# A change to a kernel

A Trainium2 kernel in raw Bass. Each change is traced through the code before it is run; then its result is given, and at the end why.

## The inputs

From the reference program:

~~~python
D_MODEL = 1024
BATCH = 1
SEQ = 2048
DEPTH = 1
CTX_LEN = 256
GRID_W = 64
CONV_WIDTH = 512
HGRN_WIDTH = 512
MIX_WIDTH = CONV_WIDTH + HGRN_WIDTH
HGRN_HEAD_DIM = 128
HGRN_HEADS = HGRN_WIDTH // HGRN_HEAD_DIM
CONV_K = 31
CONV_PAD = (CONV_K - 1) // 2
CHUNK = 64
N_EXPERTS = 16
EXPERT_FF = D_MODEL
CAPACITY_FACTOR = 2
N_MOD = 6
EPS = 1e-6
OFF_CONV_A = 0
OFF_CONV_B = OFF_CONV_A + CONV_WIDTH
OFF_Q = OFF_CONV_B + CONV_WIDTH
OFF_I = OFF_Q + HGRN_WIDTH
OFF_FF = OFF_I + HGRN_WIDTH
OFF_FB = OFF_FF + HGRN_WIDTH
OFF_G = OFF_FB + HGRN_WIDTH
IN_COLS = OFF_G + HGRN_WIDTH
kernel_name = 'hymba_conformer_hgrn2_ecmoe_dit'
_drawn_inputs = setup_inputs
def setup_inputs(seed: int = 0) -> dict:
    key = jax.random.key(seed)
    ks = jax.random.split(key, 21)
    f32 = jnp.float32
    def nrm(k, shape, scale):
        return jax.random.normal(k, shape, f32) * scale
    return {
        'x': nrm(ks[0], (BATCH, SEQ, D_MODEL), 1.0),
        'c': nrm(ks[1], (BATCH, D_MODEL), 1.0),
        'ctx': nrm(ks[2], (BATCH, CTX_LEN, D_MODEL), 1.0),
        'c_ctx': nrm(ks[3], (D_MODEL,), 1.0),
        'ada_w': nrm(ks[4], (DEPTH, D_MODEL, N_MOD * D_MODEL), D_MODEL ** -0.5),
        'ada_b': nrm(ks[5], (DEPTH, N_MOD * D_MODEL), 0.02),
        'norm1_g': 1.0 + nrm(ks[6], (DEPTH, D_MODEL), 0.02),
        'w_in': nrm(ks[7], (DEPTH, D_MODEL, IN_COLS), D_MODEL ** -0.5),
        'conv_taps': nrm(ks[8], (DEPTH, CONV_K, CONV_WIDTH), CONV_K ** -0.5),
        'conv_bias': nrm(ks[9], (DEPTH, CONV_WIDTH), 0.02),
        'conv_ln_g': 1.0 + nrm(ks[10], (DEPTH, CONV_WIDTH), 0.02),
        'conv_ln_b': nrm(ks[11], (DEPTH, CONV_WIDTH), 0.02),
        'hgrn_lb_logits': nrm(ks[12], (DEPTH + 1, 2, HGRN_WIDTH), 0.5),
        'hgrn_norm_g': 1.0 + nrm(ks[13], (DEPTH, HGRN_WIDTH), 0.02),
        'w_out': nrm(ks[14], (DEPTH, MIX_WIDTH, D_MODEL), MIX_WIDTH ** -0.5),
        'norm2_g': 1.0 + nrm(ks[15], (DEPTH, D_MODEL), 0.02),
        'router_w': nrm(ks[16], (DEPTH, D_MODEL, N_EXPERTS), D_MODEL ** -0.5),
        'w_gate': nrm(ks[17], (DEPTH, N_EXPERTS, D_MODEL, EXPERT_FF), D_MODEL ** -0.5),
        'w_up': nrm(ks[18], (DEPTH, N_EXPERTS, D_MODEL, EXPERT_FF), D_MODEL ** -0.5),
        'w_down': nrm(ks[19], (DEPTH, N_EXPERTS, EXPERT_FF, D_MODEL), EXPERT_FF ** -0.5),
        'final_g': 1.0 + nrm(ks[20], (D_MODEL,), 0.02),
    }
def setup_inputs(seed=0):
    import zlib
    import numpy as np
    out = dict(_drawn_inputs(seed))
    spreads = {}
    factors = {'ctx': 6.908,
     'c_ctx': 5.569,
     'norm1_g': 2.703,
     'conv_bias': 16.882,
     'conv_ln_g': 34.736,
     'conv_ln_b': 38.463,
     'hgrn_norm_g': 13.742,
     'final_g': 8.747,
     'norm2_g': 8.0}
    for name, (base, spread) in spreads.items():
        noise = np.random.default_rng([zlib.crc32(name.encode()), seed]).standard_normal(out[name].shape)
        drawn = base * np.exp(spread * noise) if base else spread * noise
        out[name] = __import__('jax').numpy.asarray(drawn.astype(out[name].dtype))
    for name, factor in factors.items():
        out[name] = (out[name] * factor).astype(out[name].dtype)
    return out
~~~

## The kernel

This version passes the check below. Parts that the changes do not touch are left out, as marked.

~~~python
from contextlib import ExitStack
import concourse.bass as bass
from concourse import mybir
F32 = mybir.dt.float32
BF16 = mybir.dt.bfloat16
I32 = mybir.dt.int32
U32 = mybir.dt.uint32
ACT = mybir.ActivationFunctionType
ALU = mybir.AluOpType
AX = mybir.AxisListType
P = 128
D = 1024
KD = D // P
T = 2048
TC = 256
NT = T // P
SEG = 512
# ... lines 18 to 20 left out
HEADS = 4
TAPS = 31
PAD = (TAPS - 1) // 2
GW = 64
GH = T // GW
CH = 32
NE = 16
CAP = 2 * T // NE
EPS = 1e-6
COL_A, COL_B, COL_Q, COL_I, COL_FF, COL_FB, COL_G = [512 * j for j in range(7)]
# ... lines 31 to 40 stand in the diff
        return self.nc.alloc_semaphore(name)
    def sems(self, name, n):
        return [self.sem(f"{name}{i}") for i in range(n)]
def wait(engine, sem, value):
    if not (isinstance(value, int) and value <= 0):
        engine.wait_ge(sem, value)
def peeled(engine, n, one):
# ... lines 48 to 60 stand in the diff
    groups = [(0, 2)] + [(2 + 4 * s, 4) for s in range(NSEG)]
    NQ = len(groups) * KD
    with nc.cleanup_on_exit(), ExitStack() as ctx:
        m = Mem(nc, ctx)
# ... lines 65 to 85 left out
        c_th, c_sil, c_mix, row_out = m.sem("c_th"), m.sem("c_sil"), m.sem("c_mix"), m.sem("row_out")
        mod_ps, mod_sb, modc_ps, modc_sb = m.sem("mod_ps"), m.sem("mod_sb"), m.sem("modc_ps"), m.sem("modc_sb")
        a1_ok, ss_ok, std_ok, rstd_ok, xn_ok = m.sem("a1_ok"), m.sem("ss_ok"), m.sem("std_ok"), m.sem("rstd_ok"), m.sem("xn_ok")
        tp_ps, hi_ok, hf_ok, lod_ok, lop_ok = (m.sem("tp_ps"), m.sem("hi_ok"), m.sem("hf_ok"), m.sem("lod_ok"),
# ... lines 90 to 258 left out
                        last = nc.tensor.transpose(pt[q][:, a * P:(a + 1) * P], modrow[:, j * P:(j + 1) * P], K["ident"][:])
# ... lines 260 to 289 left out
    def __init__(self, m, I):
        self.st = m.sb("wst", [P, 4, KD, P])
        self.loaded = m.sems("cw_in", 4)
        self.src = I["w_in"][0].rearrange("(k p) n -> p k n", p=P)
# ... lines 294 to 297 left out
    def __init__(self, m, I, st):
        self.src = I["w_in"][0].rearrange("(k p) n -> p k n", p=P)
        self.st = st[:, 0:2]
        self.hi = st[:, 2].rearrange("p k n -> p (k n)").bitcast(BF16).rearrange("p (d k n) -> p d k n", d=2, k=KD)
        self.lo = st[:, 3].rearrange("p k n -> p (k n)").bitcast(BF16).rearrange("p (d k n) -> p d k n", d=2, k=KD)
        self.loaded, self.hi_ok, self.lo_ok = m.sems("hw_in", 2), m.sem("hw_hi"), m.sem("hw_lo")
        self.lbr = m.sb("lbr", [P, 2, 2, HEADS])
        self.lbd = m.sb("lbd", [P, 2, HEADS])
        self.gh = m.sb("gh", [P, 2, HEADS])
        self.gb = m.sb("gb", [P, 2, HEADS])
        self.ng = m.sb("ng", [P, HEADS])
        self.par_in, self.lb_ok = m.sem("hpar_in"), m.sem("lb_ok")
# ... lines 310 to 312 left out
def conv_stage(nc, K, I, scr, CW_, GW_):
    SLAB = CW_.SLAB
    JV = 2 + NT
    WITH_U = 3 * NSEG
    WITH_TAPS = 17
    WITH_LN = 5
    KIND = [("v", j) for j in range(JV)] + [(what, r) for what in "qg" for r in range(HEADS * NSEG)]
    LN_JOBS = []
    for n in range(NSEG):
        first = WITH_U + WITH_TAPS + sum(len(x) for x in LN_JOBS)
# ... lines 323 to 333 left out
        whi = m.sb("whi", [P, 8, KD, P], BF16)
        wlo = m.sb("wlo", [P, 8, KD, P], BF16)
# ... lines 336 to 364 left out
        y_ok, yh_ok, t_ok, o_ok, mh_ok, ml_ok = (m.sem("y_ok"), m.sem("yh_ok"), m.sem("t_ok"), m.sem("o_ok"),
                                                 m.sem("mh_ok"), m.sem("ml_ok"))
# ... lines 367 to 660 left out
                        last = nc.tensor.matmul(bank[0:1, :], K["ident"][0:NSEG, r:r + 1], adab[:], start=False, stop=True)
# ... lines 662 to 704 left out
def heads_stage(nc, K, I, scr, GW_):
# ... lines 706 to 708 left out
    BLK = P // CH
    ST = SEG // P
# ... lines 711 to 740 left out
    first, seen = [], set()
    for d, s in UNITS:
        first.append(s not in seen)
        seen.add(s)
    with nc.cleanup_on_exit(), ExitStack() as ctx:
        m = Mem(nc, ctx)
        whi, wlo, wst = GW_.hi, GW_.lo, GW_.st
# ... lines 748 to 754 left out
        KK = m.sb("KK", [P, 2, SEG])
        B = m.sb("B", [P, 2, SEG])
        E = m.sb("E", [P, 2, SEG])
        QI = m.sb("QI", [P, 2, SEG])
        KT = m.sb("KT", [P, 2, SEG])
        AT = m.sb("AT", [P, 2, SEG])
        KX = m.sb("KX", [P, 2, ST * BLK * P])
        S = m.sb("S", [P, 2, ST + 1, P])
        sm = m.sb("sm", [P, 2, ST, SMW])
        se = m.sb("se", [P, 2, ST, SMW])
        lh = m.sb("lh", [P, 2, 2])
# ... lines 766 to 826 left out
        with nc.Block() as block:
# ... lines 828 to 1090 left out
                def constants(h, d):
                    nc.vector.tensor_copy(lh[:, d, 0:1], gh[:, d, bass.ds(h, 1)]).then_inc(hd_ok, 1)
                    nc.vector.tensor_copy(lh[:, d, 1:2], gb[:, d, bass.ds(h, 1)]).then_inc(hd_ok, 1)
# ... lines 1094 to 1174 left out
                def collect(h, i):
                    h, i = at(h, i)
                    s = UNITS[i][1]
                    if s < 0:
                        return
                    sl = oT[:, s * SEG:(s + 1) * SEG]
                    wait(dve, o_ps, X(h, i) + 1)
                    if first[i]:
                        nc.vector.tensor_copy(sl, po[i % 2][:]).then_inc(o_ok, 1)
                    else:
                        j = READ.index(s)
                        wait(dve, o_ok, X(h, i))
                        if j == 0:
                            wait(dve, hml_ok, h * NSEG)
                        nc.vector.tensor_tensor(of[:, j], sl, po[i % 2][:], ALU.add).then_inc(o_ok, 1)
# ... lines 1190 to 1269 left out
            def _(pe):
# ... lines 1271 to 1288 left out
                        last = nc.tensor.transpose(pk[:, t * P:(t + 1) * P], KK[:, p, t * P:(t + 1) * P], K["ident"][:])
# ... lines 1290 to 1346 left out
                def one(h, prev, cur, nxt):
                    for i in range(NU):
# ... lines 1349 to 1359 left out
                        near = there(i + 1, prev, cur, nxt)
# ... lines 1361 to 1373 left out
                for mm in range(2 * ST):
# ... lines 1375 to 1381 stand in the diff
        rw = m.sb("rw", [P, KD, NE])
# ... lines 1383 to 1391 left out
        row32 = m.sb("row", [P, 2, ROWW], I32)
        row = row32[:].bitcast(BF16)
        prob = row32[:, :, D:ROWW].bitcast(F32)
# ... lines 1395 to 1416 stand in the diff
                step(i * 2 + 3, 1, i + 1, (True, True, True))
            step(0, 0, 0, (True, False, False))
            step(1, 1, 0, (True, True, False))
            peeled(engine, NT // 2 - 1, two)
            step(NT, 0, NT // 2, (False, True, True))
# ... lines 1422 to 1424 left out
        with nc.Block() as block:
            @block.sync
            def _(sp):
# ... lines 1428 to 1445 left out
                def two(i):
                    for p in range(2):
# ... lines 1448 to 1453 left out
                        elif not (isinstance(i, int) and i == 0):
                            store_row(t - 1, 1, i - 1)
                peeled(sp, NT // 2 - 1, two)
                store_x1(NT - 2, 0, NT // 2 - 1)
                store_row(NT - 3, 1, NT // 2 - 2)
# ... lines 1459 to 1473 stand in the diff
                    wait(pool, t1_ok[p], n + 1)
                    wait(pool, x1_out[p], n * 16)
# ... lines 1476 to 1516 left out
            def _(dve):
# ... lines 1518 to 1529 left out
                def front(t, p, n):
# ... lines 1531 to 1534 left out
                    wait(dve, tp_ps[p], n)
                    nc.vector.scalar_tensor_tensor(h2[:, p], x1[:, p], st[:, p, 2:3], mrow[:, 1], ALU.mult, ALU.mult)\
                        .then_inc(hn_ok[p], 1)
                    wait(dve, hi_ok[p], n + 1)
                    nc.vector.tensor_tensor(row[:, p, D:2 * D], h2[:, p], row[:, p, 0:D], ALU.subtract).then_inc(lo_ok[p], 1)
                def route(t, p, n):
                    wait(dve, lg_ps[p], n + 1)
                    nc.vector.tensor_reduce(nm[:, p, 0:1], plg, AX.X, ALU.max, negate=True).then_inc(mx_ok[p], 1)
# ... lines 1543 to 1563 stand in the diff
                    start = isinstance(n, int) and n == 0
# ... lines 1565 to 1569 left out
                    for k in range(KD):
# ... lines 1571 to 1576 left out
                        last = nc.tensor.matmul(out, mx[p][:, 1, k, :], whi[:, k, cols], start=False, stop=(k == KD - 1))
                    if c == 1:
                        last.then_inc(out_ps[p], 1)
                def turn(p, n):
                    wait(pe, h2_ok[p], n + 1)
                    wait(pe, tp_ok[1 - p], n + p)
                    for k in range(KD):
                        last = nc.tensor.transpose(ptp[:, k // 4, (k % 4) * P:(k % 4 + 1) * P], h2[:, p, k * P:(k + 1) * P],
                                                   K["ident"][:])
                    last.then_inc(tp_ps[p], 1)
                def logits(p, n):
                    if isinstance(n, int) and n == 0:
                        wait(pe, r_in, 80)
                    wait(pe, tp_ok[p], n + 1)
                    wait(pe, ex_ok[1 - p], n + p)
                    for k in range(KD):
                        last = nc.tensor.matmul(plg, h2T[:, k * P:(k + 1) * P], rw[:, k, :], start=(k == 0),
# ... lines 1594 to 1602 stand in the diff
                    if have[2]:
                        logits(p, n - 1)
                    if have[0]:
                        project(p, n, 1)
                    if have[1]:
# ... lines 1608 to 1611 left out
class ExpertWeights:
# ... lines 1613 to 1618 left out
    def __init__(self, m, I):
        self.mats = [I["w_gate"], I["w_up"], I["w_gate"], I["w_up"], I["w_down"], I["w_down"]]
        self.st = m.sb("mwst", [P, self.NS, KD, self.FH])
        self.hi = m.sb("mwhi", [P, self.NB, KD, self.FH], BF16)
        self.lo = m.sb("mwlo", [P, self.NB, KD, self.FH], BF16)
        self.loaded, self.hi_ok, self.lo_ok = m.sems("mw_in", self.NS), m.sem("mw_hi"), m.sems("mw_lo", self.NS)
    def load(self, sp, e, b):
        src = self.mats[b][0, bass.ds(e, 1), :, :].rearrange("e (k p) n -> p (e k) n", p=P)
        c = self.HALF_OF[b] * self.FH
# ... lines 1628 to 1664 stand in the diff
        pg = [m.ps(f"pg{i}", [P, SEG]) for i in range(2)]
        g_in, gb_in, g_ps, g_sb, g_out = m.sems("gada_in", 2), m.sem("gadab_in"), m.sem("g_ps"), m.sem("g_sb"), m.sem("g_out")
        ada_v = I["ada_w"][0].rearrange("(p k) e -> p k e", k=KD)
        fin, ofs, slo, trp, ve = m.sem("tfin"), m.sem("tofs"), m.sem("tslo"), m.sem("ttrp"), m.sem("tve")
        with nc.Block() as block:
            @block.scalar
            def _(act):
                for r in range(EW.HEAD_START):
                    b, ks = EW.half(r)
                    act.wait_ge(EW.loaded[b], 16)
                    nc.scalar.activation(EW.hi[:, b, ks], EW.st[:, b, ks], ACT.Copy).then_inc(EW.hi_ok, 1)
                for n in range(2):
                    act.wait_ge(g_ps, n + 1)
# ... lines 1678 to 1684 stand in the diff
                        sp.dma_start(gadab[:], I["ada_b"][:, 10 * SEG:12 * SEG].rearrange("a (n e) -> a n e", e=SEG))\
# ... lines 1686 to 1689 left out
                sp.dma_start(scr["modrows"][6:8, :].rearrange("(a n) e -> a n e", a=1), grow[:]).then_inc(g_out, 16)
# ... lines 1691 to 1712 stand in the diff
                    nc.gpsimd.tensor_tensor(EW.lo[:, b, ks], EW.st[:, b, ks], EW.hi[:, b, ks], ALU.subtract)\
                        .then_inc(EW.lo_ok[b], 1)
# ... lines 1715 to 1730 stand in the diff
                                                accum_out=cnt3[:, p, j:j + 1]).then_inc(cnt_ok, 1)
                    dve.wait_ge(tot, b + 1)
                    nc.vector.scalar_tensor_tensor(acc[:, p, 0:3], pc[:, 4 * p:4 * p + 3], float(CAP), cand[:, p],
                                                   ALU.is_ge, ALU.mult).then_inc(a_ok, 1)
                    dve.wait_ge(a_ok, b + 1)
                    nc.vector.tensor_reduce(acc[:, 1 - p, 3:4], acc[:, p], AX.X, ALU.max).then_inc(t_ok, 1)
                thr = acc[:, STEPS % 2, 3:4]
                dve.wait_ge(t_ok, STEPS + 1)
                nc.vector.tensor_scalar(gt[:], pr[:], thr, None, ALU.is_gt, ALU.add, accum_out=cnt[:, 0:1])\
                    .then_inc(fin, 1)
                nc.vector.tensor_scalar(eq[:], pr[:], thr, None, ALU.is_equal, ALU.add, accum_out=cnt[:, 1:2])\
                    .then_inc(fin, 1)
                dve.wait_ge(fin, 2)
# ... lines 1744 to 1780 stand in the diff
                    n, k = divmod(i, KD)
# ... lines 1782 to 1784 left out
                    nc.tensor.matmul(pg[n][0:1, :], K["sil"][:, k:k + 1], gada[:, n, k, :], start=(k == 0), stop=False)
# ... lines 1786 to 1792 stand in the diff
                    nc.tensor.matmul(pc[:, 4 * p:4 * p + 3], same[:], cnt3[:, p], start=True, stop=True).then_inc(tot, 1)
# ... lines 1794 to 1798 left out
                nc.tensor.matmul(pc2[:, 2:3], same[:], cnt[:, 0:1], start=True, stop=True).then_inc(ofs, 1)
                pe.wait_ge(slo, 1)
                for half in range(2):
                    last = nc.tensor.transpose(ptr[:, half, :], slot[:, half * P:(half + 1) * P], K["ident"][:])
                last.then_inc(trp, 1)
def moe_stage(nc, K, I, scr, EW, out):
    NB, NS, HALVES, HEAD_START = EW.NB, EW.NS, EW.HALVES, EW.HEAD_START
    wst, whi, wlo, w_in, w_hi, w_lo = EW.st, EW.hi, EW.lo, EW.loaded, EW.hi_ok, EW.lo_ok
    with nc.cleanup_on_exit(), ExitStack() as ctx:
# ... lines 1808 to 1811 left out
        xhi = m.sb("xhi", [P, KD, CAP], BF16)
        xlo = m.sb("xlo", [P, KD, CAP], BF16)
        thb = m.sb("thb", [P, 2, CAP])
        hb = m.sb("hb", [P, 2, CAP])
        fhi = m.sb("fhi", [P, KD, CAP], BF16)
        flo = m.sb("flo", [P, KD, CAP], BF16)
        ysb = m.sb("ysb", [P, 2, D])
# ... lines 1819 to 1825 stand in the diff
        gate = m.sb("gate", [P, 2])
# ... lines 1827 to 1829 left out
        msq = m.sb("msq", [P, NT + 4])
        rst = m.sb("rst", [P, NT + 2])
        pgu = [m.ps(f"pgu{i}", [P, 2, CAP]) for i in range(2)]
# ... lines 1833 to 1842 stand in the diff
        fg_in, yt_in, yt_sq, yt_sd, yt_rs, yt_ok, yt_out = (m.sem("fg_in"), m.sems("yt_in", 4), m.sem("yt_sq"), m.sem("yt_sd"),
# ... lines 1844 to 1855 left out
        def experts(engine, prep, body, last=None):
# ... lines 1857 to 1859 left out
        with nc.Block() as block:
# ... lines 1861 to 1884 left out
            def _(pool):
# ... lines 1886 to 1894 stand in the diff
                    wait(pool, fl_ok, 1 if first else e * 3 - 1)
                    wait(pool, id_ok, e + 1)
                    wait(pool, tx_ps, e * 4)
                    wait(pool, gt_ok, e)
                    carrier()
                    for s in range(2):
                        pool.indirect_dma_start(out=rows32[:, s, :], out_offset=None, in_=scr["rows"],
                                                in_offset=bass.IndirectOffsetOnAxis(ap=idn[:, s:s + 1], axis=0))\
                            .then_inc(got, 16)
# ... lines 1904 to 1913 left out
                def last(e, nxt):
# ... lines 1915 to 1928 left out
                experts(pool, lambda e: prep(e, True), body, last)
                wait(pool, yg_out, 32)
            @block.scalar
            def _(act):
# ... lines 1933 to 1939 stand in the diff
                    if b < 2:
                        if not (isinstance(e, int) and e == 0):
# ... lines 1942 to 1946 left out
                    nc.scalar.activation(whi[:, b, ks], wst[:, b % NS, ks], ACT.Copy).then_inc(w_hi, 1)
# ... lines 1948 to 2002 left out
                    turn(0, 1)
# ... lines 2004 to 2015 stand in the diff
                    wait(dve, id_ps, e + 1)
                    nc.vector.tensor_copy(idf[:], pid).then_inc(idf_ok, 1)
                    wait(dve, idf_ok, e + 1)
                    wait(dve, got, e * 32)
                    wait(dve, idc_ok, e)
                    f2 = idf[:].rearrange("p (s a) -> p s a", a=2)
                    nc.vector.scalar_tensor_tensor(idn[:], f2[:, :, 1], float(P), f2[:, :, 0], ALU.mult, ALU.add)\
                        .then_inc(id_ok, 1)
# ... lines 2024 to 2030 stand in the diff
                    nc.vector.tensor_tensor(wlo[:, b, ks], wst[:, b % NS, ks], whi[:, b, ks], ALU.subtract)\
# ... lines 2032 to 2083 left out
                def body(e, nxt):
# ... lines 2085 to 2101 left out
                    for q in range(4):
# ... lines 2103 to 2110 left out
                        if not nxt:
                            gathered(q)
# ... lines 2113 to 2135 stand in the diff
                                last = nc.tensor.transpose(ptx[part][:, k, s * P:(s + 1) * P], rows[:, s, c:c + P],
# ... lines 2137 to 2143 stand in the diff
                            for b in (2 * h, 2 * h + 1):
                                wait(pe, w_lo[b % NS], 2 * (e * 2 + b // NS + 1))
                        if f < 2:
                            wait(pe, hid_ok, e * 8)
                        else:
# ... lines 2149 to 2157 stand in the diff
                        if nxt and f == 6:
# ... lines 2159 to 2162 left out
                    for q in range(4):
                        s, c = q // 2, q % 2
                        wait(pe, y_ok, e * 4 + max(0, q - 1))
                        for k in range(KD):
# ... lines 2167 to 2171 left out
                            last = nc.tensor.matmul(pd[q % 2][:], fl, whi[:, 4 + c, k, :], start=False,
# ... lines 2173 to 2181 left out
def build(nc, I, out, debug=False):
    kind = "ExternalOutput" if debug else "Internal"
    scr = {
        "modrows": nc.dram_tensor("s_modrows", [8, SEG], F32, kind=kind).ap(),
        "q": nc.dram_tensor("s_q", [HEADS, P, T], F32, kind=kind).ap(),
        "g": nc.dram_tensor("s_g", [HEADS, P, T], F32, kind=kind).ap(),
# ... lines 2188 to 2201 stand in the diff
                for t, val in (("ident", 0.0), ("identb", 0.0), ("ones", 1.0), ("mean_cw", 1.0 / CW),
                               ("mean_p", 1.0 / P), ("eps", EPS)):
                    nc.gpsimd.memset(K[t][:], val).then_inc(K["const_ok"], 1)
                wait(pool, K["const_ok"], 6)
                for t in ("ident", "identb"):
                    nc.gpsimd.affine_select(out=K[t][:], in_=K[t][:], compare_op=ALU.not_equal, fill=1.0, base=0,
                                            pattern=[[-1, P]], channel_multiplier=1).then_inc(K["const_ok"], 1)
        with ExitStack() as mixer:
# ... lines 2210 to 2213 left out
            GW_ = GateWeights(mm, I, CW_.st)
# ... lines 2215 to 2219 left out
            K["out_mx"] = [flat[t][:, 2 * KD * D:2 * KD * D + 2 * KD * P].rearrange("p (a c j) -> p a c j", a=2, c=KD)
# ... lines 2221 to 2232 stand in the diff
        "final_g"]
# ... lines 2234 to 2248 left out
~~~

## The check

Each version is built for the chip and then run in the instruction-level simulator with its race detector on. The run must end, and the outputs must be finite and agree with the reference within bounds. A version can fail by a data race, a semaphore race, a deadlock, NaN or inf, wrong values, a read of memory that it has not written, or a refusal by the build. The simulator fills memory that was never written with NaN and refuses most reads of bytes that still belong to an earlier tile.

## Change 1, to the kernel above

~~~diff
--- before.py
+++ after.py
@@ -31,10 +31,10 @@
 ROWW = D + NE
 NOT_A_SLOT = 1000.0
 class Mem:
-    def __init__(self, nc, ctx):
-        self.nc, self.ctx = nc, ctx
+    def __init__(self, nc, ctx, side=None):
+        self.nc, self.ctx, self.side = nc, ctx, side
     def sb(self, name, shape, dt=F32):
-        return self.ctx.enter_context(self.nc.sbuf_tensor(name, shape, dt))
+        return self.ctx.enter_context(self.nc.sbuf_tensor(name, shape, dt, side=self.side))
     def ps(self, name, shape, dt=F32):
         return self.ctx.enter_context(self.nc.psum_tensor(name, shape, dt))
     def sem(self, name):
@@ -48,13 +48,13 @@
     one(0)
     with engine.Fori(1, n) as i:
         one(i)
-def triple(nc, out, pairs):
+def triple(nc, out, pairs, first=True, last=True):
     n = len(pairs)
     for k, (lh, ll, rh, rl) in enumerate(pairs):
-        nc.tensor.matmul(out, lh, rh, start=(k == 0), stop=False)
+        nc.tensor.matmul(out, lh, rh, start=(first and k == 0), stop=False)
         nc.tensor.matmul(out, lh, rl, start=False, stop=False)
-        last = nc.tensor.matmul(out, ll, rh, start=False, stop=(k == n - 1))
-    return last
+        ins = nc.tensor.matmul(out, ll, rh, start=False, stop=(last and k == n - 1))
+    return ins
 def modulate_stage(nc, K, I, scr, CW_):
     NCH = 4
     LATER = (4, 5)
@@ -1375,7 +1375,42 @@
                     output(LAST, NU - 1, mm)
                 last_mean(2)
                 last_mean(3)
-def outproj_stage(nc, K, I, scr):
+class Selection:
+    NCK = P // NE
+    W = T // (P // NE)
+    STEPS = 15
+    def __init__(self, m):
+        self.Z = m.sb("Z", [P, 2, P])
+        self.zero = m.sb("zero", [P, NE])
+        self.pr = m.sb("pr", [P, self.W])
+        self.onesw = m.sb("onesw", [P, self.W])
+        self.same = m.sb("same", [P, P], BF16)
+        self.before = m.sb("before", [P, P], BF16)
+        self.digit = m.sb("digit", [P, self.STEPS, 3], U32)
+        self.z_ok, self.cst = m.sem("z_ok"), m.sem("tcst")
+        self.x1_out, self.row_out = m.sems("x1_out", 2), m.sems("orow_out", 2)
+        self.N_CST = self.NCK + 5
+    def constants(self, nc, pool, K):
+        NCK = self.NCK
+        nc.gpsimd.memset(self.zero[:], 0.0).then_inc(self.z_ok, 1)
+        nc.gpsimd.memset(self.Z[:], 0.0).then_inc(self.z_ok, 1)
+        nc.gpsimd.memset(self.same[:], 0.0).then_inc(self.cst, 1)
+        nc.gpsimd.memset(self.onesw[:], 1.0).then_inc(self.cst, 1)
+        for b in range(self.STEPS):
+            for j in range(3):
+                last = nc.gpsimd.memset(self.digit[:, b, j:j + 1], (j + 1) << (2 * (self.STEPS - 1 - b)))
+        last.then_inc(self.cst, 1)
+        sv = self.same[:].rearrange("p (c e) -> p c e", e=NE)
+        for c in range(NCK):
+            pool.wait_ge(self.cst, 3 + c)
+            nc.gpsimd.affine_select(out=sv, in_=sv, compare_op=ALU.not_equal, fill=1.0, base=-NE * c,
+                                    pattern=[[0, NCK], [-1, NE]], channel_multiplier=1).then_inc(self.cst, 1)
+        pool.wait_ge(self.cst, 3 + NCK)
+        nc.gpsimd.affine_select(out=self.before[:], in_=self.same[:], compare_op=ALU.is_ge, fill=0.0, base=-1,
+                                pattern=[[1, P]], channel_multiplier=-1).then_inc(self.cst, 1)
+        nc.gpsimd.iota(K["iot"][:], [[1, P]], base=0, channel_multiplier=0,
+                       allow_small_or_imprecise_dtypes=True).then_inc(self.cst, 1)
+def outproj_stage(nc, K, I, scr, SEL):
     with nc.cleanup_on_exit(), ExitStack() as ctx:
         m = Mem(nc, ctx)
         whi, wlo = K["out_hi"], K["out_lo"]
@@ -1395,22 +1430,20 @@
         h2T = m.sb("h2T", [P, D])
         nm = m.sb("nm", [P, 2, 4])
         pe_ = m.sb("pexp", [P, 2, NE])
-        pT = m.sb("pT", [NE, T])
         pout = [m.ps(f"pout{i}", [P, 2, SEG]) for i in range(2)]
         ptp = m.ps("ptp", [P, 2, SEG])
         plg = m.ps("plg", [P, SEG])[:, 0:NE]
-        ppt = m.ps("ppt", [P, SEG])[0:NE, 0:P]
+        ppr = m.ps("ppr", [P, SEG])
         r_in, w_hi, w_lo = m.sem("or_in"), m.sem("ow_hi"), m.sem("ow_lo")
         sc_ok = m.sem("osc_ok")
         x_in, m_in = m.sems("ox_in", 2), m.sems("om_in", 2)
         out_ps, t1_ok, x1_ok, ss_ok, sd_ok, rs_ok, hn_ok, h2_ok = (
             m.sems("oo_ps", 2), m.sems("ot1", 2), m.sems("ox1", 2), m.sems("oss", 2), m.sems("osd", 2),
             m.sems("ors", 2), m.sems("ohn", 2), m.sems("oh2", 2))
-        hi_ok, lo_ok, tp_ps, tp_ok, lg_ps, mx_ok, ex_ok, ri_ok, pr_ok, pt_ps, pt_ok = (
+        hi_ok, lo_ok, tp_ps, tp_ok, lg_ps, mx_ok, ex_ok, ri_ok, pr_ok, pt_ps, zp_ok = (
             m.sems("ohi", 2), m.sems("olo", 2), m.sems("otp", 2), m.sems("otc", 2), m.sems("olg", 2), m.sems("omx", 2),
-            m.sems("oex", 2), m.sems("ori", 2), m.sems("opr", 2), m.sems("oppt", 2), m.sems("optc", 2))
-        x1_out, row_out = m.sems("x1_out", 2), m.sems("orow_out", 2)
-        pT_out = m.sem("pT_out")
+            m.sems("oex", 2), m.sems("ori", 2), m.sems("opr", 2), m.sems("oppt", 2), m.sems("ozp", 2))
+        x1_out, row_out = SEL.x1_out, SEL.row_out
         def steps(engine, step):
             def two(i):
                 step(i * 2 + 2, 0, i + 1, (True, True, True))
@@ -1459,15 +1492,9 @@
                 store_x1(NT - 1, 1, NT // 2 - 1)
                 store_row(NT - 2, 0, NT // 2 - 1)
                 store_row(NT - 1, 1, NT // 2 - 1)
-                wait(sp, pt_ok[0], NT // 2)
-                wait(sp, pt_ok[1], NT // 2)
-                sp.dma_start(scr["pT"], pT[:]).then_inc(pT_out, 16)
-                for s in range(2):
-                    wait(sp, x1_out[s], 16 * NT // 2)
-                    wait(sp, row_out[s], 16 * NT // 2)
-                wait(sp, pT_out, 16)
             @block.gpsimd
             def _(pool):
+                SEL.constants(nc, pool, K)
                 wait(pool, r_in, 80)
                 def front(t, p, n):
                     wait(pool, x_in[p], n * 16 + 16)
@@ -1543,21 +1570,26 @@
                     wait(dve, ex_ok[p], n + 1)
                     nc.vector.reciprocal(nm[:, p, 2:3], nm[:, p, 1:2]).then_inc(ri_ok[p], 1)
                     wait(dve, ri_ok[p], n + 1)
+                    if isinstance(n, int) and n == 0:
+                        wait(dve, SEL.z_ok, 2)
+                    else:
+                        wait(dve, pt_ps[p], n)
+                        nc.vector.tensor_copy(SEL.Z[:, p, bass.ds(n * NE - NE, NE)], SEL.zero[:]).then_inc(zp_ok[p], 1)
+                    nc.vector.tensor_scalar(SEL.Z[:, p, bass.ds(n * NE, NE)], pe_[:, p], nm[:, p, 2:3], None, ALU.mult)\
+                        .then_inc(zp_ok[p], 1)
                     nc.vector.tensor_scalar(prob[:, p, :], pe_[:, p], nm[:, p, 2:3], None, ALU.mult)\
                         .then_inc(pr_ok[p], 1)
-                def collect(t, p, n):
-                    wait(dve, pt_ps[p], n + 1)
-                    nc.vector.tensor_copy(pT[:, bass.ds(t * P, P)], ppt).then_inc(pt_ok[p], 1)
                 def step(t, p, n, have):
                     if have[2]:
                         route(t - 2, p, n - 1)
                     if have[0]:
                         gated(t, p, n)
-                    if have[2]:
-                        collect(t - 2, p, n - 1)
                     if have[0]:
                         front(t, p, n)
                 steps(dve, step)
+                for p in range(2):
+                    wait(dve, pt_ps[p], NT // 2)
+                nc.vector.tensor_copy(SEL.pr[:], ppr[:, 0:2 * P]).then_inc(sc_ok, 1)
             @block.tensor
             def _(pe):
                 def project(p, n, c):
@@ -1594,9 +1626,10 @@
                                                 stop=(k == KD - 1))
                     last.then_inc(lg_ps[p], 1)
                 def spread(p, n):
-                    wait(pe, pr_ok[p], n + 1)
-                    wait(pe, pt_ok[1 - p], n + p)
-                    nc.tensor.transpose(ppt, prob[:, p, :], K["ident"][:]).then_inc(pt_ps[p], 1)
+                    wait(pe, zp_ok[p], n * 2 + 1)
+                    nc.tensor.matmul(ppr[:, p * P:(p + 1) * P], SEL.Z[:, p], K["ident"][:],
+                                     start=(isinstance(n, int) and n == 0 and p == 0), stop=True, skip_group_check=True)\
+                        .then_inc(pt_ps[p], 1)
                 def step(t, p, n, have):
                     if have[0]:
                         project(p, n, 0)
@@ -1628,37 +1661,38 @@
         sp.dma_start(self.st[:, b % self.NS], src[:, :, c:c + self.FH]).then_inc(self.loaded[b % self.NS], 16)
     def half(self, r):
         return r // 2, slice(r % 2 * KD // 2, (r % 2 + 1) * KD // 2)
-def topk_stage(nc, K, I, scr, EW):
-    NCK = P // NE
-    W = T // NCK
-    STEPS = 15
+def list_rows(nc, dve, K, e0, e1, done, before):
+    R, hv, pcol = K["R"][:, e0:e1], K["hi"][:, e0:e1], K["pcol"][:, 0:1]
+    tv = K["tcol"][:].rearrange("p c h -> p (c h)").unsqueeze(1).broadcast_to([P, e1 - e0, NT])
+    nc.vector.tensor_scalar(R[:, :, :, 2], hv, pcol, None, ALU.mult).then_inc(done, 1)
+    nc.vector.tensor_tensor(R[:, :, :, 3], hv, tv, ALU.mult).then_inc(done, 1)
+    dve.wait_ge(done, before + 2)
+    nc.vector.tensor_scalar(R[:, :, :, 0], R[:, :, :, 2], -1.0, pcol, ALU.mult, ALU.add).then_inc(done, 1)
+    nc.vector.scalar_tensor_tensor(R[:, :, :, 1], R[:, :, :, 3], -1.0, tv, ALU.mult, ALU.add).then_inc(done, 1)
+def topk_stage(nc, K, I, scr, EW, SEL):
+    NCK, W, STEPS = SEL.NCK, SEL.W, SEL.STEPS
     with nc.cleanup_on_exit(), ExitStack() as ctx:
         m = Mem(nc, ctx)
-        pr = m.sb("pr", [P, W])
-        tmp = m.sb("tmp", [P, 3, W])
-        gt = m.sb("gt", [P, W])
-        eq = m.sb("eq", [P, W])
-        cg = m.sb("cg", [P, W])
-        ce = m.sb("ce", [P, W])
-        slot = m.sb("slot", [P, W])
-        onesw = m.sb("onesw", [P, W])
-        same = m.sb("same", [P, P])
-        before = m.sb("before", [P, P])
-        cand = m.sb("cand", [P, 2, 3])
-        cnt3 = m.sb("cnt3", [P, 2, 3])
-        acc = m.sb("accp", [P, 2, 4])
-        cnt = m.sb("cnt", [P, 2])
-        base = m.sb("base", [P, 4])
+        pr, onesw, same, before = SEL.pr, SEL.onesw, SEL.same, SEL.before
+        near = Mem(nc, ctx, "right")
+        tmp = near.sb("tmp", [P, 3, W])
+        gt = near.sb("gt", [P, W])
+        eq = near.sb("eq", [P, W])
+        cg = near.sb("cg", [P, W])
+        ce = near.sb("ce", [P, W])
+        slot = near.sb("slot", [P, W])
+        cand = near.sb("cand", [P, 2, 3])
+        cnt3 = near.sb("cnt3", [P, 2, 3], BF16)
+        acc = near.sb("accp", [P, 2, 4])
+        cnt = near.sb("cnt", [P, 2], BF16)
+        base = near.sb("base", [P, 4])
         sT = m.sb("sT", [P, NE, NCK, 2])
-        hi = m.sb("thi", [P, NE, NCK, 2])
-        pcol = m.sb("pcol", [P, 1])
-        tcol = m.sb("tcol", [P, NCK, 2])
-        R = K["R"]
+        hi, pcol, tcol, R = K["hi"], K["pcol"], K["tcol"], K["R"]
         pc = m.ps("pc", [P, SEG])
         pc2 = m.ps("pc2", [P, SEG])
         ptr = m.ps("ptr", [P, 4, P])
-        p_in, cst, c_ok, cnt_ok, tot, a_ok, t_ok = (m.sem("tp_in"), m.sem("tcst"), m.sem("tc_ok"), m.sem("tcnt"),
-                                                    m.sem("ttot"), m.sem("ta_ok"), m.sem("tt_ok"))
+        col_ok, c_ok, cnt_ok, tot, a_ok, t_ok = (m.sem("tcol_ok"), m.sem("tc_ok"), m.sem("tcnt"), m.sem("ttot"),
+                                                 m.sem("ta_ok"), m.sem("tt_ok"))
         gada = m.sb("gada", [P, 2, KD, SEG])
         gadab = m.sb("gadab", [1, 2, SEG])
         grow = m.sb("grow", [1, 2, SEG])
@@ -1678,7 +1712,9 @@
                     nc.scalar.activation(grow[:, n], pg[n][0:1, :], ACT.Copy).then_inc(g_sb, 1)
             @block.sync
             def _(sp):
-                sp.dma_start(pr[:], scr["pT"].rearrange("e (c w) -> (e c) w", w=W)).then_inc(p_in, 16)
+                for i in range(2):
+                    sp.wait_ge(SEL.x1_out[i], 16 * NT // 2)
+                    sp.wait_ge(SEL.row_out[i], 16 * NT // 2)
                 for b in range(EW.NS):
                     EW.load(sp, 0, b)
                     if b == 0:
@@ -1691,22 +1727,10 @@
                 sp.wait_ge(g_out, 16)
             @block.gpsimd
             def _(pool):
-                nc.gpsimd.memset(same[:], 1.0).then_inc(cst, 1)
-                nc.gpsimd.memset(onesw[:], 1.0).then_inc(cst, 1)
                 nc.gpsimd.iota(pcol[:], [[0, 1]], base=0, channel_multiplier=1,
-                               allow_small_or_imprecise_dtypes=True).then_inc(cst, 1)
+                               allow_small_or_imprecise_dtypes=True).then_inc(col_ok, 1)
                 nc.gpsimd.iota(tcol[:], [[2, NCK], [1, 2]], base=0, channel_multiplier=0,
-                               allow_small_or_imprecise_dtypes=True).then_inc(cst, 1)
-                pool.wait_ge(cst, 4)
-                sv = same[:].rearrange("p (e c) -> p e c", c=NCK)
-                nc.gpsimd.affine_select(out=sv, in_=sv, compare_op=ALU.is_ge, fill=0.0, base=0,
-                                        pattern=[[-NCK, NE], [0, NCK]], channel_multiplier=1).then_inc(cst, 1)
-                pool.wait_ge(cst, 5)
-                nc.gpsimd.affine_select(out=sv, in_=sv, compare_op=ALU.is_ge, fill=0.0, base=NCK - 1,
-                                        pattern=[[NCK, NE], [0, NCK]], channel_multiplier=-1).then_inc(cst, 1)
-                pool.wait_ge(cst, 6)
-                nc.gpsimd.affine_select(out=before[:], in_=same[:], compare_op=ALU.is_ge, fill=0.0, base=-1,
-                                        pattern=[[1, P]], channel_multiplier=-1).then_inc(cst, 1)
+                               allow_small_or_imprecise_dtypes=True).then_inc(col_ok, 1)
                 for r in range(EW.HEAD_START - 1):
                     b, ks = EW.half(r)
                     pool.wait_ge(EW.hi_ok, r + 1)
@@ -1715,16 +1739,13 @@
             @block.vector
             def _(dve):
                 nc.vector.memset(acc[:, 0, 3:4], 0.0).then_inc(t_ok, 1)
-                dve.wait_ge(p_in, 16)
-                dve.wait_ge(cst, 7)
                 for b in range(STEPS):
                     p = b % 2
                     dve.wait_ge(t_ok, b + 1)
+                    nc.vector.tensor_tensor(cand[:, p].bitcast(U32), acc[:, p, 3:4].bitcast(U32).broadcast_to([P, 3]),
+                                            SEL.digit[:, b], ALU.bitwise_or).then_inc(c_ok, 1)
                     for j in range(3):
-                        nc.vector.tensor_scalar(cand[:, p, j:j + 1].bitcast(U32), acc[:, p, 3:4].bitcast(U32),
-                                                (j + 1) << (2 * (STEPS - 1 - b)), None, ALU.bitwise_or).then_inc(c_ok, 1)
-                    for j in range(3):
-                        dve.wait_ge(c_ok, 3 * b + j + 1)
+                        dve.wait_ge(c_ok, b + 1)
                         if b >= 1:
                             dve.wait_ge(cnt_ok, 3 * b + j - 2)
                         nc.vector.tensor_scalar(tmp[:, j], pr[:], cand[:, p, j:j + 1], None, ALU.is_ge, ALU.add,
@@ -1744,37 +1765,32 @@
                 nc.vector.tensor_tensor_scan(cg[:], onesw[:], gt[:], 0.0, ALU.mult, ALU.add).then_inc(ve, 1)
                 nc.vector.tensor_tensor_scan(ce[:], onesw[:], eq[:], 0.0, ALU.mult, ALU.add).then_inc(ve, 1)
                 dve.wait_ge(ofs, 1)
-                nc.vector.tensor_copy(base[:, 0:3], pc2[:, 0:3]).then_inc(ve, 1)
-                dve.wait_ge(ve, 3)
-                nc.vector.tensor_scalar(cg[:], cg[:], base[:, 0:1], None, ALU.add).then_inc(ve, 1)
-                nc.vector.tensor_scalar(ce[:], ce[:], base[:, 1:2], base[:, 2:3], ALU.add, ALU.add).then_inc(ve, 1)
+                nc.vector.tensor_scalar(base[:, 0:1], pc2[:, 0:1], -(NOT_A_SLOT + 1.0), None, ALU.add).then_inc(ve, 1)
+                nc.vector.tensor_copy(base[:, 3:4], pc2[:, 2:3]).then_inc(ve, 1)
+                dve.wait_ge(ve, 4)
+                nc.vector.tensor_scalar(base[:, 1:2], pc2[:, 1:2], -(NOT_A_SLOT + 1.0), base[:, 3:4], ALU.add, ALU.add)\
+                    .then_inc(ve, 1)
+                nc.vector.scalar_tensor_tensor(cg[:], cg[:], base[:, 0:1], gt[:], ALU.add, ALU.mult).then_inc(ve, 1)
                 dve.wait_ge(ve, 5)
-                nc.vector.tensor_tensor(cg[:], cg[:], gt[:], ALU.mult).then_inc(ve, 1)
-                nc.vector.scalar_tensor_tensor(eq[:], ce[:], float(CAP), eq[:], ALU.is_le, ALU.mult).then_inc(ve, 1)
+                nc.vector.tensor_scalar(base[:, 2:3], base[:, 1:2], -1.0, float(CAP) - NOT_A_SLOT - 1.0, ALU.mult, ALU.add)\
+                    .then_inc(ve, 1)
                 dve.wait_ge(ve, 7)
-                nc.vector.tensor_tensor(ce[:], ce[:], eq[:], ALU.mult).then_inc(ve, 1)
-                nc.vector.tensor_tensor(gt[:], gt[:], eq[:], ALU.add).then_inc(ve, 1)
+                nc.vector.scalar_tensor_tensor(eq[:], ce[:], base[:, 2:3], eq[:], ALU.is_le, ALU.mult).then_inc(ve, 1)
+                dve.wait_ge(ve, 8)
+                nc.vector.scalar_tensor_tensor(ce[:], ce[:], base[:, 1:2], eq[:], ALU.add, ALU.mult).then_inc(ve, 1)
                 dve.wait_ge(ve, 9)
-                nc.vector.tensor_scalar(gt[:], gt[:], -(NOT_A_SLOT + 1.0), NOT_A_SLOT, ALU.mult, ALU.add).then_inc(ve, 1)
-                nc.vector.tensor_tensor(cg[:], cg[:], ce[:], ALU.add).then_inc(ve, 1)
-                dve.wait_ge(ve, 11)
-                nc.vector.tensor_tensor(slot[:], cg[:], gt[:], ALU.add).then_inc(slo, 1)
+                nc.vector.scalar_tensor_tensor(slot[:], cg[:], NOT_A_SLOT, ce[:], ALU.add, ALU.add).then_inc(slo, 1)
                 dve.wait_ge(trp, 1)
                 for half in range(2):
-                    nc.vector.tensor_copy(sT[:, :, :, half], ptr[:, half, :].rearrange("p (e c) -> p e c", c=NCK))\
+                    nc.vector.tensor_copy(sT[:, :, :, half], ptr[:, half, :].rearrange("p (c e) -> p e c", e=NE))\
                         .then_inc(ve, 1)
-                dve.wait_ge(ve, 13)
-                nc.vector.tensor_scalar(hi[:], sT[:], float(P), None, ALU.is_ge).then_inc(ve, 1)
-                dve.wait_ge(ve, 14)
-                nc.vector.scalar_tensor_tensor(K["place"][:], hi[:].rearrange("p e c h -> p e (c h)"), -float(P),
-                                               sT[:].rearrange("p e c h -> p e (c h)"), ALU.mult, ALU.add).then_inc(ve, 1)
-                hv = hi[:].rearrange("p e c h -> p e (c h)")
-                tv = tcol[:].rearrange("p c h -> p (c h)").unsqueeze(1).broadcast_to([P, NE, NT])
-                nc.vector.tensor_scalar(R[:, :, :, 2], hv, pcol[:, 0:1], None, ALU.mult).then_inc(ve, 1)
-                nc.vector.tensor_tensor(R[:, :, :, 3], hv, tv, ALU.mult).then_inc(ve, 1)
-                dve.wait_ge(ve, 17)
-                nc.vector.tensor_scalar(R[:, :, :, 0], R[:, :, :, 2], -1.0, pcol[:, 0:1], ALU.mult, ALU.add).then_inc(ve, 1)
-                nc.vector.scalar_tensor_tensor(R[:, :, :, 1], R[:, :, :, 3], -1.0, tv, ALU.mult, ALU.add).then_inc(ve, 1)
+                dve.wait_ge(ve, 11)
+                sv = sT[:].rearrange("p e c h -> p e (c h)")
+                nc.vector.tensor_scalar(hi[:], sv, float(P), None, ALU.is_ge).then_inc(ve, 1)
+                dve.wait_ge(ve, 12)
+                nc.vector.scalar_tensor_tensor(K["place"][:], hi[:], -float(P), sv, ALU.mult, ALU.add).then_inc(ve, 1)
+                dve.wait_ge(col_ok, 2)
+                list_rows(nc, dve, K, 0, 1, ve, 13)
             @block.tensor
             def _(pe):
                 def second_gate(i):
@@ -1786,7 +1802,6 @@
                     if k == KD - 1:
                         nc.tensor.matmul(pg[n][0:1, :], K["ones"][0:1, 0:1], gadab[0:1, n, :], start=False, stop=True)\
                             .then_inc(g_ps, 1)
-                pe.wait_ge(cst, 7)
                 for b in range(STEPS):
                     p = b % 2
                     pe.wait_ge(cnt_ok, 3 * b + 3)
@@ -1819,7 +1834,7 @@
         g2 = m.sb("g2", [P, D])
         oneh = m.sb("oneh", [P, NT, P], BF16)
         Re = m.sb("Re", [P, NT, 4], BF16)
-        iot = m.sb("iot", [P, P])
+        iot = K["iot"]
         idf = m.sb("idf", [P, 4])
         idn = m.sb("idn", [P, 2], I32)
         idc = m.sb("idc", [P, 2], I32)
@@ -1833,10 +1848,11 @@
         pd = [m.ps(f"pd{i}", [P, SEG]) for i in range(2)]
         pid = m.ps("pid", [P, SEG])[:, 0:4]
         ptx = [m.ps(f"ptx{i}", [P, 4, CAP], BF16) for i in range(2)]
-        g2_in, iot_ok, fl_ok = m.sem("g2_in"), m.sem("iot_ok"), m.sem("fl_ok")
+        g2_in, fl_ok = m.sem("g2_in"), m.sem("fl_ok")
+        oh0_ok, ls_ok = m.sem("oh0_ok"), m.sem("ls_ok")
         oh_ok, id_ps, idf_ok, id_ok, idc_ok, gt_ok = (m.sem("oh_ok"), m.sem("id_ps"), m.sem("idf_ok"), m.sem("id_ok"),
                                                       m.sem("idc_ok"), m.sem("gt_ok"))
-        got, tx_ps, tx_ok = m.sem("got"), m.sem("tx_ps"), m.sem("tx_ok")
+        got, tx_ps, tx_ok = m.sem("got"), m.sem("tx_ps"), m.sems("tx_ok", 2)
         gu_ps, mth_ok, sg_ok, hid_ok, fhi_ok, flo_ok = (m.sem("gu_ps"), m.sem("mth_ok"), m.sem("msg_ok"), m.sem("hid_ok"),
                                                         m.sem("fhi_ok"), m.sem("flo_ok"))
         d_ps, y_ok, put = m.sem("d_ps"), m.sem("my_ok"), m.sem("put")
@@ -1886,9 +1902,6 @@
                 pool.dma_start(g2[:], scr["modrows"][6:8, :].rearrange("a n -> (a n)").partition_broadcast(P))\
                     .then_inc(g2_in, 16)
                 nc.gpsimd.memset(pflag[:], 0.0).then_inc(fl_ok, 1)
-                wait(pool, fl_ok, 1)
-                nc.gpsimd.iota(iot[:], [[1, P]], base=0, channel_multiplier=0,
-                               allow_small_or_imprecise_dtypes=True).then_inc(iot_ok, 1)
                 def carrier():
                     nc.gpsimd.tensor_tensor(pflag[:], pflag[:], pflag[:], ALU.mult).then_inc(fl_ok, 1)
                 def prep(e, first=False):
@@ -1933,7 +1946,7 @@
                 def turn(e, j):
                     wait(act, tx_ps, e * 4 + 2 * j + 1)
                     wait(act, gu_ps, e * 8)
-                    nc.scalar.activation(xhi[:, 4 * j:4 * j + 4, :], ptx[0][:], ACT.Copy).then_inc(tx_ok, 1)
+                    nc.scalar.activation(xhi[:, 4 * j:4 * j + 4, :], ptx[0][:], ACT.Copy).then_inc(tx_ok[0], 1)
                 def split(e, r):
                     e, (b, ks) = e + r // HALVES, EW.half(r % HALVES)
                     wait(act, w_in[b % NS], e * 32 + 16 * (b // NS) + 16)
@@ -2004,12 +2017,19 @@
                 experts(act, prep0, body)
             @block.vector
             def _(dve):
-                wait(dve, iot_ok, 1)
+                def first_list():
+                    nc.vector.tensor_copy(Re[:], K["R"][:, 0]).then_inc(oh_ok, 1)
+                    for h, sem in ((0, oh0_ok), (1, oh_ok)):
+                        ts = slice(h * NT // 2, (h + 1) * NT // 2)
+                        nc.vector.tensor_tensor(oneh[:, ts], iot[:].unsqueeze(1).broadcast_to([P, NT // 2, P]),
+                                                K["place"][:, 0, ts].unsqueeze(2).broadcast_to([P, NT // 2, P]),
+                                                ALU.is_equal).then_inc(sem, 1)
                 def token_list(e):
                     wait(dve, id_ps, e)
                     nc.vector.tensor_tensor(oneh[:], iot[:].unsqueeze(1).broadcast_to([P, NT, P]),
                                             K["place"][:, bass.ds(e, 1), :].rearrange("p e t -> p (e t)").unsqueeze(2)
                                             .broadcast_to([P, NT, P]), ALU.is_equal).then_inc(oh_ok, 1)
+                    wait(dve, ls_ok, 4)
                     nc.vector.tensor_copy(Re[:], K["R"][:, bass.ds(e, 1), :, :].rearrange("p e t j -> p (e t) j"))\
                         .then_inc(oh_ok, 1)
                 def numbers(e):
@@ -2024,7 +2044,7 @@
                 def turn(e, j):
                     wait(dve, tx_ps, e * 4 + 2 * j + 2)
                     wait(dve, gu_ps, e * 8)
-                    nc.vector.tensor_copy(xlo[:, 4 * j:4 * j + 4, :], ptx[1][:]).then_inc(tx_ok, 1)
+                    nc.vector.tensor_copy(xlo[:, 4 * j:4 * j + 4, :], ptx[1][:]).then_inc(tx_ok[1], 1)
                 def split(e, r):
                     e, (b, ks) = e + r // HALVES, EW.half(r % HALVES)
                     wait(dve, w_hi, e * HALVES + r % HALVES + 1)
@@ -2113,23 +2133,31 @@
                             if q % 2 == 1:
                                 gathered_scaled(q // 2)
                 def prep0(e):
-                    token_list(0)
+                    first_list()
                     numbers(0)
+                    list_rows(nc, dve, K, 1, NE, ls_ok, 0)
                     turn(0, 0)
                     turn(0, 1)
                 experts(dve, prep0, body)
             @block.tensor
             def _(pe):
                 def token_list(e):
-                    wait(pe, oh_ok, e * 2 + 2)
+                    start = isinstance(e, int) and e == 0
+                    if not start:
+                        wait(pe, oh_ok, e * 2 + 2)
                     wait(pe, idf_ok, e)
                     for t in range(NT):
+                        if start and t == 0:
+                            wait(pe, oh_ok, 1)
+                            wait(pe, oh0_ok, 1)
+                        if start and t == NT // 2:
+                            wait(pe, oh_ok, 2)
                         last = nc.tensor.matmul(pid, oneh[:, t, :], Re[:, t, :], start=(t == 0), stop=(t == NT - 1))
                     last.then_inc(id_ps, 1)
                 def turn(e, j):
                     wait(pe, got, e * 32 + 32)
-                    wait(pe, tx_ok, e * 4 + 2 * j)
                     for part in range(2):
+                        wait(pe, tx_ok[part], e * 2 + j)
                         for k in range(4):
                             for s in range(2):
                                 c = part * D + (4 * j + k) * P
@@ -2137,7 +2165,9 @@
                                                            K["identb"][:])
                         last.then_inc(tx_ps, 1)
                 def body(e, nxt):
-                    wait(pe, tx_ok, e * 4 + 4)
+                    start = isinstance(e, int) and e == 0
+                    for part in range(2):
+                        wait(pe, tx_ok[part], e * 2 + (1 if start else 2))
                     for f in range(8):
                         h, jj = f // 4, f % 4
                         if jj == 0:
@@ -2149,9 +2179,15 @@
                             wait(pe, hid_ok, e * 8 + f - 1)
                         for part in range(2):
                             b = 2 * h + part
-                            last = triple(nc, pgu[f % 2][:, part, :], [
-                                (whi[:, b, k, jj * P:(jj + 1) * P], wlo[:, b, k, jj * P:(jj + 1) * P], xhi[:, k, :],
-                                 xlo[:, k, :]) for k in range(KD)])
+                            pairs = [(whi[:, b, k, jj * P:(jj + 1) * P], wlo[:, b, k, jj * P:(jj + 1) * P], xhi[:, k, :],
+                                      xlo[:, k, :]) for k in range(KD)]
+                            if start and f == 0 and part == 0:
+                                triple(nc, pgu[0][:, 0, :], pairs[:4], last=False)
+                                for i in range(2):
+                                    wait(pe, tx_ok[i], 2)
+                                triple(nc, pgu[0][:, 0, :], pairs[4:], first=False)
+                            else:
+                                last = triple(nc, pgu[f % 2][:, part, :], pairs)
                         last.then_inc(gu_ps, 1)
                         if nxt and f == 2:
                             token_list(e + 1)
@@ -2188,14 +2224,15 @@
         "v": nc.dram_tensor("s_v", [HEADS, P, TC // P + NT, P], F32, kind=kind).ap(),
         "mixed": nc.dram_tensor("s_mixed", [NT, P, 2, KD, P], BF16, kind=kind).ap(),
         "rows": nc.dram_tensor("s_rows", [T, ROWW], I32, kind=kind).ap(),
-        "pT": nc.dram_tensor("s_pT", [NE, T], F32, kind=kind).ap(),
         "y": nc.dram_tensor("s_y", [T, D], F32, kind=kind).ap(),
     }
     with ExitStack() as whole:
         m = Mem(nc, whole)
+        selecting = ExitStack()
         K = {"ident": m.sb("ident", [P, P]), "identb": m.sb("identb", [P, P], BF16), "ones": m.sb("ones", [P, P]),
              "sil": m.sb("sil", [P, KD]), "mean_cw": m.sb("mean_cw", [P, P]), "mean_p": m.sb("mean_p", [P, P]), "eps": m.sb("eps", [P, 1]),
-             "const_ok": m.sem("const_ok"), "n_const": 8}
+             "const_ok": m.sem("const_ok"), "n_const": 8,
+             "iot": m.sb("iot", [P, P]), "pcol": m.sb("pcol", [P, 1]), "tcol": m.sb("tcol", [P, P // NE, 2])}
         with nc.Block() as block:
             @block.gpsimd
             def _(pool):
@@ -2221,12 +2258,15 @@
                            for t in ("hhi", "hlo")]
             K["out_lo"] = flat["hlo"][:, KD * D:2 * KD * D].rearrange("p (k n) -> p k n", k=KD)
             heads_stage(nc, K, I, scr, GW_)
-            outproj_stage(nc, K, I, scr)
+            SEL = Selection(Mem(nc, selecting, "right"))
+            outproj_stage(nc, K, I, scr, SEL)
+        K["hi"] = m.sb("hi", [P, NE, NT], BF16)
         K["place"] = m.sb("place", [P, NE, NT])
         K["R"] = m.sb("R", [P, NE, NT, 4], BF16)
         with nc.cleanup_on_exit(), ExitStack() as experts:
             EW = ExpertWeights(Mem(nc, experts), I)
-            topk_stage(nc, K, I, scr, EW)
+            topk_stage(nc, K, I, scr, EW, SEL)
+            selecting.close()
             moe_stage(nc, K, I, scr, EW, out)
 _INS = ["x", "c", "ctx", "c_ctx", "ada_w", "ada_b", "norm1_g", "w_in", "conv_taps", "conv_bias", "conv_ln_g",
         "conv_ln_b", "hgrn_lb_logits", "hgrn_norm_g", "w_out", "norm2_g", "router_w", "w_gate", "w_up", "w_down",
~~~

### Trace

1. Hunks, in order.
- `Mem` gains `side`, and every `sb` passes it.
- `triple` gains `first` and `last`.
- A new class `Selection` holds `Z`, `zero`, `pr`, `onesw`, `same` and `before` (BF16), `digit` (U32), `z_ok`, `cst`, `x1_out` and `row_out`. Its `constants` runs on Pool.
- outproj loses `pT`, `ppt`, `pt_ok` and `collect`. It gains `ppr` and `zp_ok`. Its final SP waits go.
- topk loses the `p_in` load and the `cst` waits. Its work buffers go to the right side, `cnt3` and `cnt` become BF16, candidates come from one `bitwise_or`, and the slot arithmetic and the `ve` counts are new. `list_rows` handles expert 0.
- moe takes `K["iot"]`, splits `tx_ok` in two, adds `oh0_ok` and `ls_ok`, and builds `R[1:16]` itself.
- build adds `K["iot"]`, `pcol`, `tcol` and `hi`, and closes `selecting` between topk and moe.

2. `triple`: does the split call accumulate correctly? With `pairs[:4], last=False`, k=0 gives start=True and no stop. With `pairs[4:], first=False`, every start is False and the last has stop=True. No other matmul touches `pgu[0]` between them. Default calls behave as before. `last` is rebound at part 1 of f=0 before `last.then_inc(gu_ps, 1)`.

3. `constants` counts. `same`, `onesw` and the last digit memset make cst=3. The select for c waits 3+c, up to 10 for c=7, leaving 11. `before` waits 3+8=11 and makes 12, and iota makes 13. The condition `-16c' + k - e == 0` against a zeroed `same` sets same[k, (c,e)]=1 where k mod 16 = e, for every c. `before` keeps m-k-1 >= 0. Both fit a partition layout (c e). The digits (j+1)<<28 down to (j+1)<<0 have at most two significant bits, so a memset through fp32 would still be exact.

4. PSUM in outproj: pout takes 2×2 banks, ptp 2, plg 1, ppr 1, so 8 in all. `spread` computes Z.T @ ident, thus out[m, tok] = Z[tok, m]. For tile t=2n+p the values sit in columns 16n..16n+15, so ppr[16n+e, 128p+tok] receives them: chunk n, 256 tokens.

5. Do the `has_written` bits work out? The Trainium skill's PSUM page says a `first_mm` matmul clears the bits of the whole bank over the quadrants written, and that a later matmul without it overwrites clear columns and adds to set ones. The first, p=0 n=0, has start=True and sets columns 0-127. Next, p=1 n=0 has start=False, finds clear bits and overwrites. At n=1 both halves add, with zeros everywhere outside rows 16-31. This needs Z to be zero outside the live block. At n the code zeroes columns 16(n-1)..16n-1 and writes 16n..; n=0 relies on the full memset, waited by `wait(dve, SEL.z_ok, 2)`. n=0 reaches `spread` as a Python int, because `peeled` calls `one(0)` and the argument is i+1-1. No second start=True is issued in the loop.

6. Z handshake. zp_ok[p] is 1 after n=0, 3 after n=1, 15 after n=7; PE waits 2n+1, i.e. 1, 3, 15. DVE rewrites Z only after `wait(dve, pt_ps[p], n)`, i.e. n matmuls done. Could this cycle? In step t DVE's route needs logits of the same step and the spread of tile t-4, which PE issued one two-step trip earlier. The removed `pt_ok` waits guarded `ppt`, which is gone. At the end DVE waits 8 on both pt_ps and copies 256 columns, so the bank is read only when PE has finished with it.

7. The exp buffer `pe_` now has two DVE reads. The added one precedes the `pr_ok` instruction on the same in-order queue, so a waiter on pr_ok is covered by both. `prob` has lost its PE reader, which only relaxes things.

8. Moved DMA waits. The outproj stores of x1 and row may be in flight when the stage ends. Who writes those bytes next? SP waits `x1_out` 128 and `row_out` 128 before any `EW.load`. ACT writes EW.hi after `EW.loaded`, and Pool writes EW.lo after `hi_ok`. Pool's early iotas write K buffers allocated at the start. DVE's early writes go to the right-side `near` buffers, about 8.3 KiB below Selection's 3.8 KiB. Whether outproj's left side reaches that far cannot be formed, though it gave back an 8 KiB pT. The late DVE writes of `sT`, `hi` and `place` follow `trp`, which follows PE's second-gate matmuls on gada loaded after those SP waits; the exact g_in wait is in left-out lines. The semaphores are created outside outproj's `cleanup_on_exit`; whether lines 2210 to 2213 hold another one is not visible.

9. Removed cst, p_in waits: `pr`, `same`, `digit` and `onesw` are written in the outproj block and read in the topk block. The existing place/R handoff from topk to moe carries no semaphore, so a block end must already order engine work; the Trainium skill does not say. These are engine writes, not DMAs, so the same crossing carries them.

10. BF16 counts: `accum_out` per partition is at most W=256, exact in bf16. Per the skill's VectorE page compute is fp32 internally. Products with 0/1 `same` sum in fp32 PSUM. Both matmul operands are BF16, so the types match. Would the builder refuse a bf16 accumulator? No printed line decides it.

11. Threshold loop: c_ok increments once per b, and the wait is b+1 (1, 8, 15). `cand` is [P,3] U32 from a broadcast acc and digit[:, b], an exact bit operation. b=0 reads acc[:,0,3:4] after t_ok 1. Reuse of cand[p] two steps on is behind t_ok, as each reduce follows its readers.

12. `ve` counts: scans 1, 2; base0 and base3 3, 4; wait 4; base1 5, cg 6; wait 5, base2 7; wait 7, eq 8; wait 8, ce 9; wait 9, slot. Copies make 10 and 11; wait 11, hi 12; wait 12, place 13; list_rows 14, 15, waits 15, then 16, 17. Arithmetic: base2 = -(b1+b2-1001)+256-1001 = 256-b1-b2, so `ce <= base2` is the old test. A selected slot is count-1001+1000; an unselected one is 1000. `"p (c e) -> p e c"` matches the new layout, and tcol = 2c+half.

13. moe list 0: oh_ok 1 is Re, oh0_ok 1 the first half of oneh, oh_ok 2 the second half. PE waits 1 and 1 before t=0, and 2 before t=8. Later e waits 2e+2, which agrees. `ls_ok` reaches 4 before Re copies R for e>=1, and list_rows waits 2 internally. Its inputs hi, pcol and tcol live in `whole`.

14. tx_ok: each of ACT and DVE adds 2 per expert. PE turn(e,j) waits 2e+j per part. The body for e=0 waits 1, uses k 0-3, then waits 2 before k 4-7; other e wait 2e+2. PE issues both turns before the body, so the value 2 is reachable. Pool's dropped `fl_ok` 1 wait is kept by prep(first).

15. Space: outproj shrinks by about 4 KiB; the global additions are near 0.6 KiB, plus 512 B for `hi`, which topk previously held in fp32. `selecting.close()` runs after topk released its right-side buffers, so the right stack unwinds in order.

16. Weighing: no count, layout or lifetime in the printed lines fails. The riskiest new access is the accumulating write of `ppr` through the reused `Z`, closed by `wait(dve, pt_ps[p], n)` and `wait(pe, zp_ok[p], n * 2 + 1)`. The residual doubt is the stores crossing the stage end and the bf16 accumulator in the builder. The forecast is a pass.

Verdict before the run: it passes the check (chance of passing: 80 in 100).

### Result

The version passed the check. It also gave the right result on a Trainium2 chip.

## Why change 1 passed

A near version read memory that it had not written, or went out of bounds:

~~~text
RuntimeError: Attempt to read data for sbuf tensor row (id: 100) accessed memory that's potentially conflicting with
  - tmp (line 37, 
~~~

From that version to this one:

~~~diff
--- before.py
+++ after.py
@@ -1675,15 +1675,16 @@
         m = Mem(nc, ctx)
         pr, onesw, same, before = SEL.pr, SEL.onesw, SEL.same, SEL.before
-        tmp = m.sb("tmp", [P, 3, W])
-        gt = m.sb("gt", [P, W])
-        eq = m.sb("eq", [P, W])
-        cg = m.sb("cg", [P, W])
-        ce = m.sb("ce", [P, W])
-        slot = m.sb("slot", [P, W])
-        cand = m.sb("cand", [P, 2, 3])
-        cnt3 = m.sb("cnt3", [P, 2, 3], BF16)
-        acc = m.sb("accp", [P, 2, 4])
-        cnt = m.sb("cnt", [P, 2], BF16)
-        base = m.sb("base", [P, 4])
+        near = Mem(nc, ctx, "right")
+        tmp = near.sb("tmp", [P, 3, W])
+        gt = near.sb("gt", [P, W])
+        eq = near.sb("eq", [P, W])
+        cg = near.sb("cg", [P, W])
+        ce = near.sb("ce", [P, W])
+        slot = near.sb("slot", [P, W])
+        cand = near.sb("cand", [P, 2, 3])
+        cnt3 = near.sb("cnt3", [P, 2, 3], BF16)
+        acc = near.sb("accp", [P, 2, 4])
+        cnt = near.sb("cnt", [P, 2], BF16)
+        base = near.sb("base", [P, 4])
         sT = m.sb("sT", [P, NE, NCK, 2])
         hi, pcol, tcol, R = K["hi"], K["pcol"], K["tcol"], K["R"]
~~~

The easiest break is the end of `outproj_stage`. The change moves the waits on `SEL.x1_out` and `SEL.row_out` from outproj's SP stream to topk's, and drops `dve.wait_ge(p_in, 16)`. The last stores may therefore still be reading outproj's `row` and `x1` when topk's DVE starts. The threshold loop writes `tmp` at once and waits for no store.

`near = Mem(nc, ctx, "right")` keeps this right: `tmp` and its ten companions are taken from the right side, away from the left-side buffers of outproj. The other printed early writers are held back: `EW.load` comes after SP's two pairs of waits, and the ACT and Pool splits follow the loads. Pool's iotas write `pcol` and `tcol`, which exist from the start of `build`.

The near version took `tmp` with `m.sb`, on the left, where outproj's space had just been freed. Its message names a read of `row` conflicting with `tmp`; the likely reader is an unfinished row store, though the message names no instruction. Only the side differs between the two versions.

The rule comes from the code and the message: a buffer whose DMA is unfinished must not be overlaid by an unordered writer. The DMA skill page says that the ordering available is the completion semaphore. Before the change, SP waited inside outproj for both stores and `pT_out`.

The trace in hindsight. Step 8 decided it: it saw the stores crossing the stage end and the right-side placement, but left the reach of outproj's buffers open. The near run shows that the left placement overlaps `row`; the passing run shows that the right one does not.

Step 8 is false in "about 8.3 KiB": 3072 + 5120 + 24 + 12 + 32 + 4 + 16 = 8280 bytes, 8.1 KiB. It is also false in "Selection's 3.8 KiB": 1024 + 64 + 1024 + 1024 + 256 + 256 + 180 = 3828 bytes, 3.7 KiB.

Step 8 rested on left-out lines for `g_in`, step 9 on a guess about block ends, and step 14 on unprinted issue order for PE's turns. The result also settles step 10's doubt: the build took the BF16 `accum_out`.

To carry over. When waits on output stores move from one stage into the next, list every write of the next stage that does not follow those waits, and check that its buffer lies apart from the buffers the stores still read, the allocation side included.
